# A change to a kernel

A Trainium2 kernel in Tile. Each change is traced through the code before it is run; then its result is given, and at the end why.

## The inputs

From the reference program:

~~~python
D_MODEL = 1024
BATCH = 1
SEQ = 256
DEPTH = 2
CTX_LEN = 256
GRID_W = 64
HEAD_DIM = 64
ROPE_BASE = 10000.0
EPS = 1e-6
BLOCK = 128
DIFF_HEADS = D_MODEL // (2 * HEAD_DIM)
DIFF_V_DIM = 2 * HEAD_DIM
HY_WIDTH = D_MODEL
HY_BANDS = 16
HY_EMB_DIM = 1 + 2 * HY_BANDS
HY_FF = 64
HY_FAST_DECAY = 0.3
HY_SLOW_DECAY = 1.5
HY_TARGET = 1e-2
SHORT_CONV = 3
SWA_Q_HEADS = D_MODEL // HEAD_DIM
SWA_KV_HEADS = 4
SWA_GROUP = SWA_Q_HEADS // SWA_KV_HEADS
WINDOW = 128
N_BRANCH = 3
N_EXPERTS = 16
D_EXPERT = 1024
CAPACITY_FACTOR = 2
IN_WIDTHS = (DIFF_HEADS * 2 * HEAD_DIM, DIFF_HEADS * 2 * HEAD_DIM, DIFF_HEADS * DIFF_V_DIM,
             3 * HY_WIDTH, SWA_Q_HEADS * HEAD_DIM, SWA_KV_HEADS * HEAD_DIM, SWA_KV_HEADS * HEAD_DIM,
             N_BRANCH * D_MODEL)
D_IN = sum(IN_WIDTHS)
kernel_name = "hybrid_diffattn_hyena_swa_ecmoe_dit"
_drawn_inputs = setup_inputs
def setup_inputs(seed: int = 0) -> dict:
    key = jax.random.key(seed)
    ks = jax.random.split(key, 28)
    D, L = D_MODEL, DEPTH
    def nrm(k, shape, s):
        return jax.random.normal(k, shape, jnp.float32) * s
    return {
        'x': nrm(ks[0], (BATCH, SEQ, D), 1.0),
        'c': nrm(ks[1], (BATCH, D), 1.0),
        'ctx': nrm(ks[2], (BATCH, CTX_LEN, D), 1.0),
        'c_ctx': nrm(ks[3], (D,), 1.0),
        'w_mod': nrm(ks[4], (L, D, 6 * D), 0.5 * D ** -0.5),
        'b_mod': nrm(ks[5], (L, 6 * D), 0.02),
        'norm1_g': 1.0 + nrm(ks[6], (L, D), 0.02),
        'norm2_g': 1.0 + nrm(ks[7], (L, D), 0.02),
        'w_in': nrm(ks[8], (L, D, D_IN), D ** -0.5),
        'diff_lambda': nrm(ks[9], (L, 4, HEAD_DIM), 0.1),
        'diff_subln_g': 1.0 + nrm(ks[10], (L, DIFF_V_DIM), 0.02),
        'hy_conv_w': nrm(ks[11], (L, SHORT_CONV, 3 * HY_WIDTH), SHORT_CONV ** -0.5),
        'hy_conv_b': nrm(ks[12], (L, 3 * HY_WIDTH), 0.02),
        'hy_ff_w1': nrm(ks[13], (L, HY_EMB_DIM, HY_FF), HY_EMB_DIM ** -0.5),
        'hy_ff_b1': nrm(ks[14], (L, HY_FF), 0.02),
        'hy_ff_w2': nrm(ks[15], (L, HY_FF, HY_FF), HY_FF ** -0.5),
        'hy_ff_b2': nrm(ks[16], (L, HY_FF), 0.02),
        'hy_ff_w3': nrm(ks[17], (L, HY_FF, 2 * HY_WIDTH), HY_FF ** -0.5),
        'hy_sin_freq': 1.0 + nrm(ks[18], (L, HY_FF), 0.02),
        'hy_bias': nrm(ks[19], (L, HY_WIDTH), 1.0),
        'swa_sink': nrm(ks[20], (L, SWA_Q_HEADS), 0.5),
        'w_branch': nrm(ks[21], (L, N_BRANCH, D, D), D ** -0.5),
        'w_out': nrm(ks[22], (L, D, D), D ** -0.5),
        'router_w': nrm(ks[23], (L, D, N_EXPERTS), D ** -0.5),
        'moe_w1': nrm(ks[24], (L, N_EXPERTS, D, D_EXPERT), D ** -0.5),
        'moe_w3': nrm(ks[25], (L, N_EXPERTS, D, D_EXPERT), D ** -0.5),
        'moe_w2': nrm(ks[26], (L, N_EXPERTS, D_EXPERT, D), D_EXPERT ** -0.5),
        'final_g': 1.0 + nrm(ks[27], (D,), 0.02),
    }
def setup_inputs(seed=0):
    import zlib
    import numpy as np
    out = dict(_drawn_inputs(seed))
    spreads = {}
    factors = {'norm1_g': 4.652,
     'norm2_g': 6.616,
     'diff_lambda': 6.986,
     'diff_subln_g': 64.0,
     'hy_conv_b': 4.914,
     'hy_ff_b1': 8.0,
     'hy_ff_b2': 8.0,
     'hy_sin_freq': 8.0,
     'swa_sink': 8.0,
     'final_g': 9.661}
    for name, (base, spread) in spreads.items():
        noise = np.random.default_rng([zlib.crc32(name.encode()), seed]).standard_normal(out[name].shape)
        drawn = base * np.exp(spread * noise) if base else spread * noise
        out[name] = __import__('jax').numpy.asarray(drawn.astype(out[name].dtype))
    for name, factor in factors.items():
        out[name] = (out[name] * factor).astype(out[name].dtype)
    return out
~~~

## The kernel

This version passes the check below. Parts that the changes do not touch are left out, as marked.

~~~python
import math
from collections import deque
from contextlib import ExitStack
import numpy as np
import concourse.bass as bass
import concourse.tile as tile
from concourse import mybir
from concourse._compat import with_exitstack
F32 = mybir.dt.float32
F32R = mybir.dt.float32r
BF = mybir.dt.bfloat16
I32 = mybir.dt.int32
# ... lines 13 to 16 left out
KT = 8
T = 256
L = 2
# ... lines 20 to 29 stand in the diff
EPS = 1e-6
WINDOW = 128
# ... lines 32 to 36 left out
SWAP = list(range(16, 32)) + list(range(16))
BUFS = {"a16": 7, "a8": 4, "a4": 8, "a2": 8, "a1": 3, "t": 18, "t2": 1}
def constants():
    f = np.float32
    ident = np.eye(128, dtype=f)
# ... lines 42 to 47 left out
    rc = np.stack([c, c], axis=2).reshape(T, HD).T
# ... lines 49 to 64 left out
    wl = (f(2.0 * math.pi) * np.arange(T, dtype=f)[:, None] / f(T)).astype(f)
    fb = np.linspace(1e-4, 15, 16, dtype=f)[None, :]
    a = (fb * wl).astype(np.float64)
    emb = np.concatenate([tl.astype(np.float64), np.cos(a), -np.sin(a)], axis=-1).T.astype(f)
    dl = np.abs(np.linspace(math.log(1e-2) / 0.3, math.log(1e-2) / 1.5, D, dtype=f))
    dec = np.exp((-tl * dl).astype(np.float64)).astype(f)
    return {"cst": cst, "cst2": cst2, "dft": dft, "emb": emb, "dec": dec}
class Arena:
    def __init__(self):
        self.free = []
        self.owed = 0
        self.gone, self.out = None, 0
# ... lines 77 to 90 left out
class Slot:
    def __init__(self, arena, task, slab, i):
        self.arena, self.task, self.slab, self.i = arena, task, slab, i
        self.ap = slab[:, i, :]
    def v(self, *shape):
# ... lines 96 to 99 left out
        names = "abcd"[:len(shape)]
        kw = {c: m for c, m in zip(names[1:], shape[1:])}
        return ap.rearrange(f"p ({' '.join(names)}) -> p {' '.join(names)}", **kw)
    def drop(self):
        if self.slab is self.arena.gone:
            self.arena.out -= 1
        else:
            self.arena.free.append((self.slab, self.i))
# ... lines 108 to 169 stand in the diff
        return self.arena.alloc()
    def retire(self, slab):
        ar, n = self.arena, slab.shape[1]
        while len(ar.free) - ar.owed < n:
            self.force()
        ar.retire(slab)
        while ar.out:
            self.force()
    def drain(self, group):
        while any(t.group == group for t in (*self.live, *self.wait)):
            self.force()
class Block:
    def __init__(self, srcs, hl, n, evac, pre=None):
# ... lines 183 to 189 stand in the diff
        self.pool = ctx.enter_context(tc.tile_pool(name="rot", bufs=1))
# ... lines 191 to 197 stand in the diff
    def new_arena(self, n):
        self.bg.arena = Arena()
        for _ in range(n):
# ... lines 201 to 218 stand in the diff
        self.mm(out, ah, bh, start, False)
        self.mm(out, ah, bl, False, False)
# ... lines 221 to 227 stand in the diff
    def vcopy(self, out, in_):
        self.nc.vector.tensor_copy(out, in_)
# ... lines 230 to 232 left out
    def tt(self, out, a, b, op, eng=None):
        (eng or self.nc.vector).tensor_tensor(out=out, in0=a, in1=b, op=op)
    def stt(self, out, in0, scalar, in1, op0, op1):
        self.nc.vector.scalar_tensor_tensor(out=out, in0=in0, scalar=scalar, in1=in1, op0=op0, op1=op1)
    def ts(self, out, in0, s1, s2, op0, op1=None, eng=None):
        eng = eng or self.nc.vector
# ... lines 239 to 242 left out
    def split(self, hi, lo, src, eng=None):
# ... lines 244 to 266 left out
    def setup(self, bl):
        nc, A = self.nc, self.A
# ... lines 269 to 271 left out
        self.ident = self.cst[:, 0:128]
# ... lines 273 to 275 left out
        xt = self.sb("a16", [128, 4, D], name="xtok")
# ... lines 277 to 284 left out
        self.modc = [self.keep([128, 6, KT, 2], name=f"mod{l}") for l in range(L)]
        wm = []
        for i in range(4):
            t = self.sb("a16", [128, 2, 2 * D], name="wm0")
            if i == 3:
                self.load_block(bl[0])
            sync(t, A["w_mod"][0].rearrange("(k p) n -> p k n", p=128)[:, 2 * i:2 * i + 2, 0:2 * D])
            wm += [t[:, 0], t[:, 1]]
            if i == 0:
# ... lines 294 to 300 stand in the diff
                at = {}
                for n in ("norm1_g", "norm2_g", "hy_bias", "hy_conv_b", "diff_subln_g"):
                    v = A[n].rearrange("l (k p) -> (l k) p", p=128)
                    sync(ra[r:r + v.shape[0]], v)
                    at[n] = r
                    r += v.shape[0]
                at["final_g"] = r
                sync(ra[r:r + 8], A["final_g"].rearrange("(k p) -> k p", p=128))
# ... lines 309 to 311 left out
        self.ones = self.keep([128, 128], name="ones")
# ... lines 313 to 325 left out
        xT = self.sb("a16", [128, KT, 512], name="xT")
        self.xT = xT
# ... lines 328 to 349 left out
        for l in range(L):
            def at8(n, c=8):
                return q[:, at[n] + l * c:at[n] + (l + 1) * c]
            self.prm.append(dict(bmod=q[:, 106 + 48 * l:154 + 48 * l], n1=at8("norm1_g"), n2=at8("norm2_g"),
                                 hyb=at8("hy_bias"), cb=at8("hy_conv_b", 24), subg=at8("diff_subln_g", 1),
# ... lines 355 to 371 stand in the diff
        self.make_h(rbc, 0)
        self.aff = self.keep([128, 2, 2, NE], name="aff")
# ... lines 374 to 377 left out
        self.sink = self.keep([128, 32], name="sink")
        self.nsink = self.keep([128, 32], name="nsink")
        self.wr = self.keep([128, L, KT, NE], name="wr")
# ... lines 381 to 383 left out
    def late(self, q):
        nc, A = self.nc, self.A
        dma = nc.sync.dma_start
        dma(self.spill, self.xT)
        rc = [self.sb("a2", [128, 128], name="rc") for _ in range(2)]
        for l in range(L):
            dma(rc[l][0:72], A["hy_conv_w"][l].rearrange("j (k p) -> (j k) p", p=128))
        lamr = self.sb("a2", [128, 512], name="lamr")
        dma(lamr, A["diff_lambda"].rearrange("l a d -> (l a d)").partition_broadcast(128))
        dma(self.sink, A["swa_sink"].rearrange("l h -> (l h)").partition_broadcast(128))
        dma(self.wr.rearrange("p l k e -> p (l k) e"), A["router_w"].rearrange("l (k p) e -> p (l k) e", p=128))
# ... lines 395 to 401 stand in the diff
        self.vcopy(m[:, 0:192], st2[0][:, 128:320])
        self.vcopy(m[:, 192:512], st2[1])
        self.vcopy(self.identb, self.ident)
        p = self.bank([128, 144])
        for l in range(L):
            self.tr(p[:, 72 * l:72 * l + 72], rc[l][0:72])
        self.vcopy(q[:, 202:346], p)
        lv = lamr.rearrange("p (l a d) -> p l a d", l=L, a=4)
# ... lines 410 to 419 left out
        self.extra = self.sb("a16", [128, 8, 512], name="arena")
        self.bg.arena.grow(self.extra)
        yield 0.0
    def bcast_rows(self, r, nt):
        p = self.bank([128, nt * 128], "m")
        for i in range(nt):
            dg = self.sb("a1", [128, 128], name="dg")
            self.ts(dg, self.ident, r[:, i:i + 1], None, OP.mult)
            self.mm(p[:, i * 128:(i + 1) * 128], self.ones, dg, True, True)
        return p
    def mod_load(self, l, v, k):
        t = self.sb("a4", [128, D], name="wm")
        self.nc.sync.dma_start(t, self.A["w_mod"][l, k * 128:(k + 1) * 128, v * D:(v + 1) * D])
        return t
# ... lines 434 to 440 stand in the diff
                w = raw.popleft()
                for c in range(4):
# ... lines 443 to 460 stand in the diff
        o = self.modc[l][:, v].rearrange("p (c i) s -> p c i s", i=2)
        b = self.prm[l]["bmod"][:, v * 8:(v + 1) * 8].rearrange("p (c i) -> p c i", i=2)
        for i in range(2):
            self.tt(o[:, :, i, :], p[:, i, :, 0:2], b[:, :, i, None].to_broadcast([128, 4, 2]), OP.add)
    def mod_G(self, l, v):
        g = self.prm[l]["n1" if v == 1 else "n2"]
        m = self.modc[l][:, v]
# ... lines 468 to 471 left out
        ns = 2 if l < L - 1 else 1
# ... lines 473 to 482 left out
    def dft_load(self, slots):
        for j, z in enumerate(slots):
            self.nc.sync.dma_start(z.v(2, 256), self.A["dft"][:, j])
    def dft_split(self, t, slots):
        for j, z in enumerate(slots):
            self.split(t[:, 0, j], t[:, 1, j], z.v(2, 256), self.nc.gpsimd)
        return [(t[:, 0, j], t[:, 1, j]) for j in range(len(slots))]
# ... lines 490 to 501 stand in the diff
        self.ts(n, a, 1.0 / (2.0 * math.pi), MAGIC, OP.mult, OP.add)
# ... lines 503 to 510 left out
    def filter(self, task, l):
        nc, A = self.nc, self.A
        W = 128
        slots = [self.bg.arena.alloc(task) for _ in range(4)]
        fs = [z.ap[:, i * 256:(i + 1) * 256] for z in slots for i in range(2)]
        def part(i):
            return fs[i].rearrange("p (a c) -> p a c", a=2)
        w3, dec = part(0)[0:64], part(1)
        emb, arg, rnd, z = fs[2][0:33], fs[3][0:64], fs[4][0:64], fs[7][0:64]
        w12 = fs[5][0:64, 0:128].rearrange("p (a c) -> p a c", a=2)
        def load(c0):
            nc.sync.dma_start(w3, A["hy_ff_w3"][l].rearrange("f (d c) -> f d c", d=2)[:, :, c0:c0 + W])
            nc.sync.dma_start(dec, A["dec"].rearrange("(a p) c -> p a c", p=128)[:, :, c0:c0 + W])
        nc.sync.dma_start(emb, A["emb"])
# ... lines 525 to 544 stand in the diff
                p = self.bank([128, 2, W])
# ... lines 546 to 559 stand in the diff
            self.ts(rn, pn, EPS, None, OP.add)
            nc.vector.reciprocal(rn, rn)
            nc.vector.memset(h[1][0:1, 0, :], 0.0)
            for j, op in enumerate((OP.add, OP.subtract)):
                hs = part(4 + j)
# ... lines 565 to 571 stand in the diff
                        for x in range(2):
                            self.mm(p[:, f], dft[j][x][:, tt, f * 128:(f + 1) * 128], hx[:, tt], tt == 0 and x == 0, tt == 1 and x == 1)
# ... lines 574 to 580 stand in the diff
        else:
            for z in slots:
                z.drop()
    def make_h(self, rb, l, nt=512):
        hi = self.sb("a16", [128, KT, nt], F32R, name="hhi")
        lo = self.sb("a16", [128, KT, nt], F32R, name="hlo")
        m = self.modc[l]
# ... lines 588 to 604 left out
        b.raw = self.sb("a4", [128, KT, 128], name="wraw")
        for (p, k, c), src in b.srcs:
            self.nc.sync.dma_start(b.raw[p, k, c], src)
    def split_block(self, b, eng=None):
        b.wh = self.sb("a4", [128, KT, 128], F32R, name="wh")
        b.wl = self.sb("a4", [128, KT, 128], F32R, name="wl")
# ... lines 611 to 615 left out
        b.raw = None
# ... lines 617 to 619 left out
    def run_blocks(self, bl, light, ahead=2, first=3):
        nl = ns = first
        for j, b in enumerate(bl):
# ... lines 623 to 625 left out
            while nl < len(bl) and nl - ns < (3 if j else 1):
                self.load_block(bl[nl])
                nl += 1
            if j < first:
                if j == 0:
                    for c in bl[:first]:
                        if c.pre:
                            c.pre()
# ... lines 634 to 639 stand in the diff
                continue
            if b.pre:
                b.pre()
# ... lines 643 to 654 stand in the diff
        self.nc.vector.stream_shuffle(sh, v, mask=SWAP)
# ... lines 656 to 668 left out
    def diff_task(self, l, h, q, k, vr, nq):
        return lambda task: self.diff_gen(task, l, h, q, k, vr, nq)
# ... lines 671 to 676 stand in the diff
        vr.drop()
# ... lines 678 to 684 stand in the diff
            k0, n = (0, 512) if t < 2 else (256, 256)
            P, sm, nm = [], self.tiny(2), self.tiny(2)
            for m in range(2):
                p = self.bank([128, n])
                r = slice(m * 64, m * 64 + 64)
                self.mm(p, q.ap[r, t * 128:(t + 1) * 128], k.ap[r, k0:k0 + n], True, True)
# ... lines 691 to 704 left out
        def pv(t, w):
            n, wt = w.n, w.v(w.n, 128)
            p = self.bank([128, 128])
            for i in range(n):
                self.mm(p, wt[:, i], vt[:, 4 - n + i], i == 0, i == n - 1)
            w.drop()
            self.vcopy(y[:, t], p)
# ... lines 712 to 745 stand in the diff
        self.acopy(self.Y[l, 0][:, h], p, scale=self.gsub[:, l:l + 1])
        yield 0.0
    def swa_task(self, l, g, m, q, k, t, last):
        return lambda task: self.swa_gen(task, l, g, m, q, k, t, last)
    def swa_gen(self, task, l, g, m, q, k, t, last):
        nc = self.nc
# ... lines 752 to 757 stand in the diff
            r = slice(hh * 64, hh * 64 + 64)
            qs = q.ap[r, t * 128:(t + 1) * 128]
            p = self.bank([128, n])
            if t < 2:
                self.mm(p[:, 0:256], self.identb, self.mask[:, t], True, False)
                self.mm(p[:, 0:256], qs, k[r, 0:256], False, True)
                self.mm(p[:, 256:512], qs, k[r, 256:512], True, True)
# ... lines 765 to 772 left out
            nc.scalar.activation(e, p, AF.Exp, bias=nm, accum_out=sm)
            nc.scalar.activation(es, sk, AF.Exp, bias=nm)
            self.tt(sm, sm, es, OP.add)
# ... lines 776 to 788 stand in the diff
                self.mm(p[hh * 64:hh * 64 + 64], self.svt[g][:, 4 - n + i, hh * 64:hh * 64 + 64],
                        W[hh].v(n, 128)[:, i], i == 0, i == n - 1, 2)
        for w in W:
            w.drop()
        self.vcopy(self.Y[l, 2][:, g * 4 + m, t * 128:(t + 1) * 128], p)
        yield 0.0
# ... lines 795 to 802 left out
    def hyena_gen(self, task, l, cs, u3):
        ns = 2
        nc = self.nc
        ar = self.bg.arena
# ... lines 807 to 813 stand in the diff
                self.tr(p[:, tt, s], uv[:, s, tt * 128:(tt + 1) * 128])
        uh = self.sb("a2", [128, 2, ns * 128], F32R, name="uh")
        ul = self.sb("a2", [128, 2, ns * 128], F32R, name="ul")
# ... lines 817 to 823 stand in the diff
            p = self.bank([128, 2, ns * 128])
            for ft in range(2):
                sl = slice(ft * 128, (ft + 1) * 128)
                for tt in range(2):
                    self.mm3(p[:, ft], (dh[:, tt, sl], dl[:, tt, sl]), (uh[:, tt], ul[:, tt]), tt == 0, tt == 1)
            U.append(p.rearrange("p f (s c) -> p f s c", s=ns))
# ... lines 830 to 835 left out
        Yc = []
        for (ja, jb, op) in ((0, 1, OP.subtract), (1, 0, OP.add)):
# ... lines 838 to 844 left out
            self.split(yh, yl, a)
# ... lines 846 to 852 stand in the diff
            for ft in range(2):
                for j in range(2):
                    yh, yl = Yc[j]
                    ch, cl = self.dft[2 + j]
                    self.mm3(p[:, s], (yh[:, ft, s], yl[:, ft, s]), (ch[:, ft], cl[:, ft]), n == 0, n == 3)
# ... lines 858 to 871 left out
    def mixer(self, l):
        nc, A = self.nc, self.A
        full = l < L - 1
        nq = 4 if full else 2
        nt = nq * 128
        ns = nq // 2
# ... lines 878 to 887 left out
            def f():
                if full:
                    self.Y[l, b] = self.sb("a16", [128, KT, nt], name="Y")
                elif b == 1:
                    self.Y[l, b] = self.pair[:, 1]
                else:
                    self.pair = self.sb("a16", [128, 2, KT, nt], name="Y")
                    self.Y[l, b] = self.pair[:, 0]
            return f
        def ev_q(key, n, scale):
            def f(p):
                r = self.bg.slot()
                self.acopy(r.ap[:, 0:n], p, scale=scale)
                self.rope(r.ap)
                st[key] = r
            return f
        def pre_hy():
            self.bg.drain("filter")
# ... lines 906 to 921 left out
        def diff_in():
            for h in range(NH):
                def ev_v(p, h=h):
                    vr = self.bg.slot()
# ... lines 926 to 930 left out
        def branch(b, first, group):
            def pre():
                self.bg.drain(group)
# ... lines 934 to 940 left out
                    self.yb = tuple(self.sb("a16", [128, KT, nt], F32R, name="yb") for _ in range(2))
                else:
                    t = self.sb("a16", [128, 2, KT, nt], F32R, name="yb")
# ... lines 944 to 956 left out
                        self.merged = self.sb("a16", [128, KT, nt], name="merged") if full else self.pair[:, 1]
# ... lines 958 to 973 left out
        def swa_in():
            for j in range(2):
                def ev_sv(p, j=j):
                    if j == 0:
                        self.svt = [self.sb("a2", [128, 4, 128], name="svt") for _ in range(2)]
                    vr = self.bg.slot()
# ... lines 980 to 1007 left out
        def halve(k):
            hi, lo, m = self.mg[0][:, k], self.mg[1][:, k], self.merged[:, k]
# ... lines 1010 to 1013 left out
                self.mg = tuple(self.sb("a16", [128, KT, nt], F32R, name="mg") for _ in range(2))
            else:
                t = self.sb("a16", [128, 2, KT, nt], F32R, name="mg")
                self.mg = (t[:, 0], t[:, 1])
        def reload():
            self.xT = self.sb("a16", [128, KT, 512], name="xT")
# ... lines 1020 to 1033 left out
        if full:
            ev = bl[-2].evac
# ... lines 1036 to 1042 stand in the diff
                self.bg.add("post", lambda task, j=j: self.post(l, j, nq))
                if j == 4:
                    vs = [(l, 5)]
                    self.bg.add("modA", lambda task: self.mod_run(vs, 2, 1300.0, 19000.0 if full else 11000.0))
            add(cols(A["w_out"][l], j * 128), lambda: self.mg, nt, ev_o, pre_out if j == 0 else None)
        return bl
    def post_start(self, l, nq):
        self.acc = self.bank([128, 256])
        self.ssum = self.sb("t2", [128, nq, KT], name="ssum")
        if l < L - 1:
            self.xr = [self.sb("a8", [128, nq, D], BF, name="xr") for _ in range(3)]
        else:
            t = [self.sb("a8", [128, 2, nq, D], BF, name="xr") for _ in range(2)]
            self.xr = [t[0][:, 0], t[0][:, 1], t[1][:, 0]]
# ... lines 1057 to 1063 stand in the diff
        for s in range(ns):
            self.mm(self.acc[32 * s:32 * s + NE], self.gw[l][:, s, k], xT[:, k, s * 256:(s + 1) * 256], k == 0, k == KT - 1, ns)
        xr = [x[:, :, z] for x in self.xr]
        d = self.sb("a2", [128, nq, 128], name="xd")
        sq = self.sb("a1", [128, 128], name="sq")
        for i in range(nq):
            self.nc.scalar.activation(sq, p[:, i], AF.Square, accum_out=self.ssum[:, i, k:k + 1])
# ... lines 1071 to 1082 left out
    def moe(self, l):
        nc, A = self.nc, self.A
        nq = 4 if l < L - 1 else 2
        ns = nq // 2
# ... lines 1087 to 1096 left out
        self.mw = []
        self.mused = 0
        def fill(room):
            while len(self.mw) < min(len(chunks), self.mused + room):
                i = len(self.mw)
                if l == L - 1 and i % 7 == 6:
                    t = []
                    for h in range(2):
                        w = self.sb("a8", [128, 2, D], name="mw")
                        nc.sync.dma_start(w, chunks[i][:, 2 * h:2 * h + 2])
                        t += [w[:, 0], w[:, 1]]
                else:
                    w = self.sb("a16", [128, 4, D], name="mw")
                    nc.sync.dma_start(w, chunks[i])
                    t = [w[:, k] for k in range(4)]
                self.mw.append(t)
        def body():
# ... lines 1114 to 1125 stand in the diff
            mx = self.tiny(nq)
            m3 = mx.rearrange("p (i s) -> p i s", i=2)
            nc.vector.reduce_max(m3, aff, axis=AX.X)
            mb = m3[:, :, :, None].to_broadcast([128, 2, ns, NE])
            self.tt(aff, aff, mb, OP.subtract)
            nc.scalar.activation(aff, aff, AF.Exp)
            nc.vector.reduce_sum(m3, aff, axis=AX.X)
# ... lines 1133 to 1139 stand in the diff
                self.tr(p[0:E2, i * 128:(i + 1) * 128], aff[:, i].rearrange("p s e -> p (s e)"))
            wk = self.sb("a1", [E2, 256], name="wk")
            self.vcopy(wk, p[0:E2])
            for _ in range(4):
                m8 = self.tiny(8)
                nc.vector.max(m8[0:E2], wk)
# ... lines 1146 to 1154 stand in the diff
            mt = self.mt[:, 0:2 * E2].rearrange("p (i e) -> p i e", i=2)
# ... lines 1156 to 1159 left out
            self.mm(p[:, 0], self.tri, mb16[:, 0], True, True)
# ... lines 1161 to 1167 stand in the diff
                for s in range(ns):
# ... lines 1169 to 1201 left out
            def back(g):
                p = self.bank([128, nq, 128])
                for s in range(ns):
                    for i in range(2):
                        sg = self.sb("a1", [128, 4, CAP], name="sg")
                        self.tt(sg, S[:, s, i, g * 128:(g + 1) * 128].rearrange("p (e c) -> p e c", e=4),
                                aff[:, i, s, g * 4:g * 4 + 4, None].to_broadcast([128, 4, CAP]), OP.mult)
                        self.tr(p[:, s * 2 + i], sg.rearrange("p e c -> p (e c)"))
                sgt[g] = self.sb("a2", [128, nq, 128], name="sgt")
# ... lines 1211 to 1224 stand in the diff
                    yS[g] = [self.sb("a4", [128, D], name="yS") for _ in range(ns)]
                st = lambda k: xg[g][k // 4][:, k % 4, j, :]
                w = self.mw[6 * e:6 * e + 6]
# ... lines 1228 to 1274 left out
            for e in range(NE):
# ... lines 1276 to 1290 left out
                if e == NE - 2:
                    self.bg.drain("filter")
# ... lines 1293 to 1316 left out
    def run(self):
# ... lines 1318 to 1320 left out
        for l in range(L):
# ... lines 1322 to 1325 left out
            fill, body = self.moe(l)
# ... lines 1327 to 1342 left out
def kernel(**inputs):
# ... lines 1344 to 1346 left out
    arrays, A = {}, {}
    for name, a in [(n, inputs[n]) for n in _INS] + list(constants().items()):
        a = np.ascontiguousarray(a)
        arrays[f"in_{name}_dram"] = a
        A[name] = nc.dram_tensor(f"in_{name}_dram", a.shape, mybir.dt.from_np(a.dtype), kind="ExternalInput").ap()
# ... lines 1352 to 1356 left out
~~~

## The check

Each version is built for the chip and then run in the instruction-level simulator with its race detector on. The run must end, and the outputs must be finite and agree with the reference within bounds. A version can fail by a data race, a semaphore race, a deadlock, NaN or inf, wrong values, a read of memory that it has not written, or a refusal by the build. The simulator fills memory that was never written with NaN and refuses most reads of bytes that still belong to an earlier tile. Tile gives a tile its slot at its first write; tiles of one tag take their slots in the order in which the code first writes them, while other ready work may be reordered; a deadlock over slots is found when the kernel is built. The race detector takes semaphore waits and drains, with what follows from them, as order. Queue order serves between TensorE's matmuls and transposes, except in the row-tile case below; on another engine it does not order a compute instruction's write after an earlier compute instruction's read, whatever the distance. It also counts as data races, when nothing orders them, two engines on one PSUM bank and 32-partition quadrant, reads included; two matmuls from different row tiles of one tiling mode into one bank and quadrant; and two Pool instructions in which different Q7 cores both read or both write the same 16 partitions, the cores being counted from each operand's start partition. A wait on an engine's compute instruction covers its earlier compute instructions. Most reads of SBUF or PSUM bytes last written under another tensor's name are refused, padding included.

## Change 1, to the kernel above

~~~diff
--- before.py
+++ after.py
@@ -20,10 +20,9 @@
 NE = 16
 CAP = 32
 WCUT = 4
-LAT = 1.0
-FLAT = 1.0
 WIDTH = 4
-RATE = 0.8
+BACKLOG = 4000.0
+BURST = 2
 FILTER_E = 2
 HD = 64
 NH = 8
@@ -108,62 +107,147 @@
         if self.task is not None:
             self.task.used -= 1
             self.arena.owed += 1
+class Model:
+    def __init__(self):
+        self.t = dict.fromkeys(("PE", "ACT", "DVE", "POOL", "DMA", "SP"), 0.0)
+        self.wrote, self.read = {}, {}
+        self.tags, self.birth, self.last = {}, {}, {}
+    @staticmethod
+    def keys(ap):
+        step = max(int(ap.ap[0][0]), 1)
+        lo = int(ap.offset) % step
+        hi = lo + sum((int(n) - 1) * abs(int(m)) for m, n in ap.ap[1:])
+        return [(ap.name, i) for i in range(lo // 256, hi // 256 + 1)]
+    def ready(self, aps):
+        return max((self.wrote.get(k, 0.0) for ap in aps for k in self.keys(ap)), default=0.0)
+    def tile(self, ap, tag, bufs):
+        live = self.tags.setdefault(tag, [])
+        if len(live) >= bufs:
+            old = min(live, key=lambda n: self.last.get(n, 0.0))
+            live.remove(old)
+            self.birth[ap.name] = self.last.get(old, 0.0)
+        live.append(ap.name)
+    def op(self, eng, outs, ins, cost):
+        t = max(self.t[eng], self.ready(ins) + 60.0)
+        for ap in outs:
+            t = max(t, self.birth.get(ap.name, 0.0))
+            for k in self.keys(ap):
+                t = max(t, self.wrote.get(k, 0.0), self.read.get(k, 0.0))
+        end = t + cost
+        self.t[eng] = end
+        done = end + (170.0 if eng == "PE" else 60.0)
+        for ap in outs:
+            self.last[ap.name] = max(self.last.get(ap.name, 0.0), done)
+            for k in self.keys(ap):
+                self.wrote[k] = done
+        for ap in ins:
+            self.last[ap.name] = max(self.last.get(ap.name, 0.0), done)
+            for k in self.keys(ap):
+                self.read[k] = max(self.read.get(k, 0.0), done)
+    def dma(self, out, src):
+        n = 1
+        for _, c in out.ap:
+            n *= int(c)
+        t = max(self.t["SP"], self.birth.get(out.name, 0.0))
+        for k in self.keys(out):
+            t = max(t, self.read.get(k, 0.0), self.wrote.get(k, 0.0))
+        self.t["SP"] = t
+        end = max(self.t["DMA"], t + 1400.0) + n * 4 / 360.0
+        self.t["DMA"] = end
+        self.last[out.name] = end + 600.0
+        for k in self.keys(out):
+            self.wrote[k] = end + 600.0
+class Engine:
+    def __init__(self, eng, name, model):
+        self.eng, self.name, self.model = eng, name, model
+    def __getattr__(self, attr):
+        f = getattr(self.eng, attr)
+        if not callable(f):
+            return f
+        def call(*args, **kw):
+            m = self.model
+            named = [(str(i), a) for i, a in enumerate(args)] + list(kw.items())
+            aps = [(k, a) for k, a in named if hasattr(a, "ap") and hasattr(a, "offset")]
+            outs = [a for k, a in aps if k in ("0", "out", "accum_out")]
+            ins = [a for k, a in aps if k not in ("0", "out", "accum_out")]
+            if attr == "dma_start":
+                if outs[0].name in m.birth or outs[0].name in m.last or "SB" in str(outs[0].space):
+                    m.dma(outs[0], ins[0])
+            else:
+                n = max(int(a.free_size()) if callable(a.free_size) else int(a.free_size) for _, a in aps)
+                ps = any(bass.MemoryType.PSUM in str(a.space).upper() or "PS" == str(a.space)[-2:] for _, a in aps)
+                if self.name == "ACT":
+                    cost = (51.0 if ps else 94.0) + 0.835 * n
+                elif self.name == "DVE":
+                    cost = 68.0 + (6.3 if attr == "reciprocal" else 1.042) * n + (60.0 if ps else 0.0)
+                else:
+                    cost = 150.0 + 2.1 * n
+                m.op(self.name, outs, ins, cost)
+            return f(*args, **kw)
+        return call
+class Core:
+    def __init__(self, nc, model):
+        self.tensor = nc.tensor
+        for attr, name in (("vector", "DVE"), ("scalar", "ACT"), ("gpsimd", "POOL"), ("sync", "SP")):
+            setattr(self, attr, Engine(getattr(nc, attr), name, model))
 class Task:
     def __init__(self, group, gen, need):
         self.group, self.need, self.used = group, need, 0
         self.ready = 0.0
         self.gen = gen(self)
 class Background:
-    def __init__(self, width=WIDTH, rate=RATE):
+    def __init__(self, model):
         self.wait, self.live = deque(), deque()
-        self.width, self.rate = width, rate
-        self.credit = 0.0
-        self.now = 0.0
+        self.model = model
         self.arena = None
+    @property
+    def now(self):
+        return self.model.t["PE"]
     def add(self, group, gen, need=0):
         self.wait.append(Task(group, gen, need))
     def start(self):
         ar = self.arena
-        while self.wait and len(self.live) < self.width and \
+        while self.wait and len(self.live) < WIDTH and \
                 (not self.wait[0].need or len(ar.free) - ar.owed >= self.wait[0].need):
             t = self.wait.popleft()
             if t.need:
                 ar.owed += t.need
             t.ready = self.now
             self.live.append(t)
+            self.step(t)
     def step(self, t):
-        t0 = self.now
         try:
-            t.ready = next(t.gen)
-            t.ready = self.now + t.ready * (FLAT if t.group == "filter" else LAT)
+            y = next(t.gen)
+            delay, aps = y if isinstance(y, tuple) else (0.0, y) if isinstance(y, list) else (y, [])
+            t.ready = max(self.now + delay, self.model.ready(aps))
         except StopIteration:
             assert t.used == 0
             if t.need:
                 self.arena.owed -= t.need
             self.live.remove(t)
-        self.credit -= self.now - t0
+    def busy(self):
+        m = self.model.t
+        return max(m["ACT"], m["DVE"]) > self.now + BACKLOG
     def force(self):
         self.start()
         self.step(min(self.live, key=lambda t: t.ready))
-    def pump(self, ns):
-        self.credit = min(self.credit + ns * self.rate, 3000.0)
-        self.start()
-        if self.credit > 0:
-            for t in self.live:
-                if t.ready <= self.now:
-                    self.step(t)
-                    break
-    def idle(self, ns):
-        end = self.now + ns
+    def pump(self, steps=BURST):
+        for _ in range(steps):
+            self.start()
+            if self.busy():
+                return
+            t = next((t for t in self.live if t.ready <= self.now), None)
+            if t is None:
+                return
+            self.step(t)
+    def until(self, aps):
         while True:
             self.start()
+            end = self.model.ready(aps)
             t = min(self.live, key=lambda t: t.ready, default=None)
-            if t is None or t.ready > end:
-                break
-            self.now = max(self.now, t.ready)
+            if t is None or max(t.ready, self.now) + 200.0 > end:
+                return
             self.step(t)
-        self.now = max(self.now, end)
-        self.credit = 0.0
     def slot(self):
         while len(self.arena.free) - self.arena.owed < 1:
             self.force()
@@ -183,7 +267,8 @@
         self.srcs, self.hl, self.n, self.evac, self.pre = srcs, hl, n, evac, pre
 class Kernel:
     def __init__(self, ctx, tc, A, out, dbg=None, layers=L, stop=None):
-        self.tc, self.nc, self.A, self.out, self.dbg = tc, tc.nc, A, out, dbg or {}
+        self.model = Model()
+        self.tc, self.nc, self.A, self.out, self.dbg = tc, Core(tc.nc, self.model), A, out, dbg or {}
         self.layers, self.stop = layers, stop
         self.cnt = 0
         self.one = ctx.enter_context(tc.tile_pool(name="one", bufs=1))
@@ -191,7 +276,7 @@
         self.ps = ctx.enter_context(tc.tile_pool(name="ps", bufs=1, space=bass.MemoryType.PSUM))
         self.dram = ctx.enter_context(tc.tile_pool(name="scr", bufs=1, space=bass.MemoryType.DRAM))
         ctx.enter_context(tc.manual_schedule())
-        self.bg = Background()
+        self.bg = Background(self.model)
         self.Y, self.K = {}, {}
         self.flip = 0
         self.dft = None
@@ -201,18 +286,24 @@
             self.bg.arena.grow(self.sb("a8", [128, 4, 512], name="arena"))
     def sb(self, tag, shape, dt=F32, name="w"):
         self.cnt += 1
-        return self.pool.tile(shape, dt, name=f"{name}_{self.cnt}", tag=tag, bufs=BUFS[tag])
+        t = self.pool.tile(shape, dt, name=f"{name}_{self.cnt}", tag=tag, bufs=BUFS[tag])
+        self.model.tile(t, tag, BUFS[tag])
+        return t
     def keep(self, shape, dt=F32, name="k"):
         self.cnt += 1
         return self.one.tile(shape, dt, name=f"{name}_{self.cnt}")
     def bank(self, shape, tag="b"):
         self.cnt += 1
-        return self.ps.tile(shape, F32, name=f"p_{self.cnt}", tag=tag, bufs={"b": 5, "d": 2, "m": 1}[tag])
+        n = {"b": 5, "d": 2, "m": 1}[tag]
+        t = self.ps.tile(shape, F32, name=f"p_{self.cnt}", tag=tag, bufs=n)
+        self.model.tile(t, tag, n)
+        return t
     def tiny(self, n, dt=F32):
         return self.sb("t", [128, n], dt, "t")
     def mm(self, out, lhsT, rhs, start, stop, tiles=1):
         n = int(np.prod(out.shape[1:]))
-        self.bg.now += max(56.0, n * (1.67 if lhsT.dtype == F32 else 0.42)) / tiles
+        slow = lhsT.dtype == F32R and n < 192
+        self.model.op("PE", [out], [lhsT, rhs], max(27.0, 213.0 if slow else n * (1.67 if lhsT.dtype == F32 else 0.42)) / tiles)
         self.nc.tensor.matmul(out, lhsT=lhsT, rhs=rhs, start=start, stop=stop, skip_group_check=tiles > 1)
     def mm3(self, out, a, b, start, stop):
         (ah, al), (bh, bl) = a, b
@@ -221,7 +312,7 @@
         self.mm(out, al, bh, False, stop)
     def tr(self, out, in_):
         n = in_.shape[0]
-        self.bg.now += 119.0
+        self.model.op("PE", [out], [in_], 108.0)
         self.nc.tensor.transpose(out, in_, self.ident[:n, :n])
     def acopy(self, out, in_, scale=1.0):
         self.nc.scalar.activation(out, in_, AF.Copy, scale=scale)
@@ -294,7 +385,7 @@
                 self.hyc = self.keep([64, 6], name="hyc")
                 self.new_arena(4)
                 self.bg.add("filter", lambda task: self.filter(task, 0), 4)
-                self.bg.idle(0.0)
+                self.bg.start()
             if i == 1:
                 ra, rb = self.sb("a2", [128, 128], name="ra"), self.sb("a2", [128, 128], name="rb")
                 r = 0
@@ -355,17 +446,16 @@
                                  fin=q[:, at["final_g"]:at["final_g"] + 8],
                                  cw=q[:, 202 + 72 * l:274 + 72 * l].rearrange("p (j k) -> p j k", j=3)))
         acc = [self.bank([128, 256], "d") for _ in range(2)]
-        self.bg.idle(3000.0)
         for k in range(KT):
+            self.bg.until([wm[k]])
             for v in range(2):
                 for c in range(4):
                     self.mm(acc[v][c * 32:(c + 1) * 32, :], self.sc[:, k, :], wm[k][:, v * D + c * 256:v * D + (c + 1) * 256],
                             k == 0, k == KT - 1, 4)
-            self.bg.idle(2000.0)
             if k == 4:
                 self.split_block(bl[0])
         for v in (1, 0):
-            list(self.mod_out(0, v, acc[v], 0.0))
+            list(self.mod_out(0, v, acc[v]))
         self.mod_G(0, 1)
         self.split_block(bl[1])
         self.split_block(bl[2], nc.vector)
@@ -395,7 +485,7 @@
         st2 = [self.sb("a2", [128, 320], name="st2") for _ in range(2)]
         for i in range(2):
             dma(st2[i], A["cst2"][:, i * 320:(i + 1) * 320])
-        yield 4000.0
+        yield [self.sink, self.wr, lamr, *rc, *st2]
         self.ts(self.nsink, self.sink, -1.0, None, OP.mult)
         m = self.mask.rearrange("p a b -> p (a b)")
         self.vcopy(self.tri, st2[0][:, 0:128])
@@ -434,7 +524,7 @@
     def mod_run(self, vs, depth, wait, delay=3000.0):
         todo = [(l, v, k) for l, v in vs for k in range(KT)]
         raw = deque(self.mod_load(*todo.pop(0)) for _ in range(depth))
-        yield delay
+        yield (delay, [raw[0]])
         for l, v in vs:
             acc = self.bank([128, 256], "m")
             for k in range(KT):
@@ -443,18 +533,19 @@
                     self.mm(acc[c * 32:(c + 1) * 32, :], self.sc[:, k, :], w[:, c * 256:(c + 1) * 256], k == 0, k == KT - 1, 4)
                 if todo:
                     raw.append(self.mod_load(*todo.pop(0)))
-                yield wait
-            yield from self.mod_out(l, v, acc, 1500.0)
-            yield 0.0
+                yield (wait, [raw[0]] if raw else [])
+            yield from self.mod_out(l, v, acc)
+            yield [self.modc[l][:, v]]
             if v in (1, 4):
                 self.mod_G(l, v)
             if v == 4:
+                yield [self.modc[l][:, 4]]
                 self.router_prep(l)
                 yield 0.0
-    def mod_out(self, l, v, acc, wait):
+    def mod_out(self, l, v, acc):
         m = self.sb("a1", [128, 256], name="mrow")
         self.vcopy(m, acc)
-        yield wait
+        yield [m]
         p = self.bank([128, 2, 4, 32])
         for i in range(2):
             self.tr(p[:, i].rearrange("p c j -> p (c j)"), m[:, i * 128:(i + 1) * 128])
@@ -490,12 +581,12 @@
     def transform(self, task, slots=None):
         slots = slots or [self.bg.arena.alloc(task) for _ in range(4)]
         self.dft_load(slots)
-        yield 8000.0
+        yield [z.ap for z in slots]
         t = self.sb("a16", [128, 2, 4, 2, 256], F32R, name="dfth")
         self.dft = self.dft_split(t, slots)
         for z in slots:
             z.drop()
-        yield 3000.0
+        yield [t]
     def sin_layer(self, p, l, j, a, n, z):
         f, b = self.hyc[:, l:l + 1], self.hyc[:, 2 * j + l:2 * j + l + 1]
         self.ts(a, p, b, f, OP.add, OP.mult)
@@ -525,20 +616,23 @@
         nc.sync.dma_start(w12[0:33, 0], A["hy_ff_w1"][l])
         nc.sync.dma_start(w12[:, 1], A["hy_ff_w2"][l])
         load(0)
-        yield 20000.0 if l == 0 else 45000.0
+        yield [emb, w12]
         p = self.bank([128, 256])
         self.mm(p[0:64], w12[0:33, 0], emb, True, True)
         self.sin_layer(p[0:64], l, 1, arg, rnd, z)
-        yield 7000.0
+        yield [z]
         p = self.bank([128, 256])
         self.mm(p[0:64], w12[:, 1], z, True, True)
         self.sin_layer(p[0:64], l, 2, arg, rnd, z)
-        yield 7000.0
+        yield [z]
         self.dft_load(slots[1:3])
-        yield 8000.0 if l == 0 else 40000.0
+        yield [x.ap for x in slots[1:3]]
+        while l and len(self.mw) - self.mused > 4:
+            yield 3000.0
         ft = self.sb("a16", [128, 2, 2, 2, 256], F32R, name="ft")
         dft = self.dft_split(ft, slots[1:3])
         K = self.sb("a16", [128, 2, 2, D], name="K")
+        yield [ft, w3, dec]
         for c0 in range(0, D, W):
             h = [part(2), part(3)]
             for d in range(2):
@@ -546,14 +640,14 @@
                 for tt in range(2):
                     self.mm(p[:, tt], z[:, tt * 128:(tt + 1) * 128], w3[:, d, :], True, True)
                 self.tt(h[d], p, dec, OP.mult)
-            yield 3000.0
+            ab = [part(4 + d) for d in range(2)]
+            for d in range(2):
+                nc.scalar.activation(ab[d], h[d], AF.Abs)
+            yield ab
             pn = self.bank([128, W])
             for d in range(2):
-                ab = part(4 + d)
-                nc.scalar.activation(ab, h[d], AF.Abs)
                 for tt in range(2):
-                    self.mm(pn, self.ones, ab[:, tt], d == 0 and tt == 0, d == 1 and tt == 1)
-            yield 2000.0
+                    self.mm(pn, self.ones, ab[d][:, tt], d == 0 and tt == 0, d == 1 and tt == 1)
             rn = fs[6][:, 0:W]
             if c0 + W < D:
                 load(c0 + W)
@@ -565,7 +659,7 @@
                 self.tt(hs, h[0], h[1], op)
                 hx = self.sb("a2", [128, 2, 2, W], F32R, name="hx")
                 self.split(hx[:, :, 0], hx[:, :, 1], hs, nc.gpsimd)
-                yield 3000.0
+                yield [hx]
                 p = self.bank([128, 2, 2, W])
                 for f in range(2):
                     for tt in range(2):
@@ -574,7 +668,7 @@
                 self.vcopy(hs, p[:, :, 0])
                 self.tt(hs, hs, p[:, :, 1], OP.add)
                 self.tt(K[:, j, :, c0:c0 + W], hs, rn[:, None, :].to_broadcast([128, 2, W]), OP.mult)
-                yield 0.0 if l == 0 or j == 0 else 12000.0
+                yield [w3, dec] if j else 0.0
         self.K[l] = K
         if l == 0:
             yield from self.transform(task, slots)
@@ -634,6 +728,7 @@
                     hi, lo = b.hl()
                     ps = [self.bank([128, c.n], "d" if i < 2 else "b") for i, c in enumerate(bl[:first])]
                     for k in range(KT):
+                        self.bg.until([hi[:, k], lo[:, k]])
                         for c, p in zip(bl, ps):
                             self.mm3(p, (c.wh[:, k], c.wl[:, k]), (hi[:, k, 0:c.n], lo[:, k, 0:c.n]), k == 0, k == KT - 1)
                 b.evac(ps[j])
@@ -643,12 +738,12 @@
             hi, lo = b.hl()
             p = self.bank([128, b.n], "d")
             for k in range(KT):
-                t0 = self.bg.now
+                self.bg.until([b.wh[:, k], b.wl[:, k], hi[:, k], lo[:, k]])
                 self.mm3(p, (b.wh[:, k], b.wl[:, k]), (hi[:, k, 0:b.n], lo[:, k, 0:b.n]), k == 0, k == KT - 1)
                 if k < KT - 1:
-                    self.bg.pump(self.bg.now - t0)
+                    self.bg.pump()
             b.evac(p)
-            self.bg.pump(self.bg.now - t0)
+            self.bg.pump()
     def rope(self, raw, n=256):
         v = raw[:, 0:n]
         sh = self.sb("a1", [128, n], name="sh")
@@ -671,6 +766,7 @@
     def diff_gen(self, task, l, h, q, k, vr, nq):
         nc = self.nc
         ar = self.bg.arena
+        yield [vr.ap]
         p = self.bank([128, 4, 128])
         for i in range(4):
             self.tr(p[:, i], vr.ap[:, i * 128:(i + 1) * 128])
@@ -678,7 +774,7 @@
         vs = ar.alloc(task)
         vt = vs.v(4, 128)
         self.vcopy(vt, p)
-        yield 2500.0
+        yield [q.ap, k.ap]
         y = self.sb("a2", [128, nq, 128], name="yd")
         ss = self.tiny(4)
         def scores(t):
@@ -712,34 +808,35 @@
             jk = self.sb("a1", [128, 128], name="jk")
             nc.scalar.activation(jk, y[:, t], AF.Square, accum_out=ss[:, t:t + 1])
         w0 = scores(0)
-        yield 2500.0
+        yield 0.0
         w1 = scores(1)
-        yield 2500.0
+        yield [w0.ap]
         w0 = self.turn(w0, task)
-        yield 2500.0
+        yield [w1.ap, w0.ap]
         w1 = self.turn(w1, task)
         pv(0, w0)
-        yield 2000.0
         if nq == 4:
+            yield 0.0
             w0 = scores(2)
+            yield [w1.ap]
             pv(1, w1)
-            yield 1000.0
             w1 = scores(3)
-            yield 4000.0
+            yield [w0.ap]
             w0 = self.turn(w0, task)
+            yield [w1.ap, w0.ap]
             w1 = self.turn(w1, task)
-            yield 2500.0
             pv(2, w0)
+            yield [w1.ap]
             pv(3, w1)
         else:
+            yield [w1.ap]
             pv(1, w1)
         for z in (q, k, vs):
             z.drop()
-        yield 2000.0
         r = self.tiny(4)
         self.rsqrt(r[:, :nq], ss[:, :nq], nq, 1.0 / 128)
         self.tt(y, y, r[:, :nq, None].to_broadcast([128, nq, 128]), OP.mult)
-        yield 4000.0
+        yield [y]
         p = self.bank([128, nq * 128])
         for i in range(nq):
             self.tr(p[:, i * 128:(i + 1) * 128], y[:, i])
@@ -752,6 +849,7 @@
         ar = self.bg.arena
         n = 512 if t < 2 else 256
         W = []
+        yield [q.ap, k]
         for hh in range(2):
             hd = l * 16 + g * 8 + hh * 4 + m
             sk, nsk = self.sink[:, hd:hd + 1], self.nsink[:, hd:hd + 1]
@@ -776,13 +874,13 @@
             nc.vector.reciprocal(es, sm)
             self.ts(e, e, es, None, OP.mult)
             W.append(w)
-            yield 500.0 if hh == 0 else 4000.0
+            yield 0.0 if hh == 0 else [x.ap for x in W]
         if last:
             q.drop()
         n //= 128
         for hh in range(2):
             W[hh] = self.turn(W[hh], task)
-        yield 2500.0
+        yield [x.ap for x in W]
         p = self.bank([128, 128])
         for i in range(n):
             for hh in range(2):
@@ -807,7 +905,7 @@
         x0, uv, v = [z.v(ns, 256) for z in u3]
         self.tt(uv, uv, v, OP.mult, nc.gpsimd)
         u3[2].drop()
-        yield 4000.0
+        yield [uv]
         p = self.bank([128, 2, ns, 128])
         for tt in range(2):
             for s in range(ns):
@@ -817,7 +915,7 @@
         pf = p.rearrange("p a s c -> p a (s c)")
         self.acopy(uh, pf)
         self.tt(ul, pf, uh.bitcast(F32), OP.subtract)
-        yield 2500.0
+        yield [uh, ul]
         U = []
         for j in range(2):
             dh, dl = self.dft[j]
@@ -846,7 +944,7 @@
             sa.drop()
             sb.drop()
             Yc.append((yh, yl))
-        yield 8000.0
+        yield [x for y in Yc for x in y]
         p = self.bank([128, ns, 256])
         for s in range(ns):
             n = 0
@@ -1036,7 +1134,7 @@
             bl[-2].evac = lambda p, ev=ev: (ev(p), reload())
         for j in range(KT):
             def ev_o(p, j=j):
-                self.fill(min(j + 1, 4) if full else max(1, j))
+                self.fill(min(j + 1, 4) if full else min(max(1, j), 5))
                 for s in range(ns):
                     sl = slice(s * 256, s * 256 + 256)
                     self.stt(self.xT[:, j, sl], p[:, sl], self.modc[l][:, 2, j, s:s + 1], self.xT[:, j, sl], OP.mult, OP.add)
@@ -1057,7 +1155,7 @@
     def post(self, l, k, nq):
         ns = nq // 2
         xT, z = self.xT, slice(k * 128, (k + 1) * 128)
-        yield 1500.0
+        yield [xT[:, k, 0:nq * 128]]
         p = self.bank([128, nq, 128])
         for i in range(nq):
             self.tr(p[:, i], xT[:, k, i * 128:(i + 1) * 128])
@@ -1114,12 +1212,12 @@
             self.bg.drain("post")
             xT = self.xT
             lg, r = self.lg, self.r
-            self.bg.idle(2500.0)
+            self.bg.until([lg])
             pl = [self.bank([128, 2, NE]) for _ in range(ns)]
             for s in range(ns):
                 for i in range(2):
                     z = slice(32 * s, 32 * s + NE)
-                    nc.tensor.transpose(pl[s][:, i], lg[z, i * 128:(i + 1) * 128], self.ident[z, z])
+                    self.tc.nc.tensor.transpose(pl[s][:, i], lg[z, i * 128:(i + 1) * 128], self.ident[z, z])
             aff = self.aff.rearrange("p a s e -> p (a s e)")[:, 0:nq * NE].rearrange("p (a s e) -> p a s e", a=2, s=ns)
             for t in range(nq):
                 self.stt(aff[:, t % 2, t // 2], pl[t // 2][:, t % 2], r[:, t:t + 1], self.cr[l][:, t // 2], OP.mult, OP.add)
@@ -1133,7 +1231,7 @@
             nc.vector.reciprocal(mx, mx)
             self.tt(aff, aff, mb, OP.mult)
             xr = self.xr
-            self.bg.idle(1500.0)
+            self.bg.until([aff])
             E2 = ns * NE
             p = self.bank([128, 256])
             for i in range(2):
@@ -1146,9 +1244,9 @@
                 w2 = self.sb("a1", [E2, 256], name="wk")
                 nc.vector.match_replace(w2, m8[0:E2], wk, -1.0)
                 wk = w2
-            self.bg.idle(4000.0)
             mk = self.sb("a1", [E2, 256], name="mk")
             self.ts(mk, wk, 0.0, None, OP.is_lt)
+            self.bg.until([mk])
             p = self.bank([128, 2, E2])
             for i in range(2):
                 self.tr(p[:, i], mk[:, i * 128:(i + 1) * 128])
@@ -1161,7 +1259,6 @@
             self.mm(p[:, 1], self.onesb, mb16[:, 0], True, False)
             self.mm(p[:, 1], self.tri, mb16[:, 1], False, True)
             self.stt(mt, p, 1.0, mt, OP.add, OP.mult)
-            self.bg.idle(2500.0)
             S = self.sb("a4", [128, ns, 2, 512], BF, name="S")
             xg, sgt, yS = {}, {}, {}
             def select(g):
@@ -1211,14 +1308,13 @@
                 self.vcopy(sgt[g], p)
             def prod(out, st, ws):
                 for k in range(KT):
-                    t0 = self.bg.now
                     w = ws[k // 4]
                     for c in range(NC):
                         self.mm(out[c * M:(c + 1) * M, :], st(k), w[k % 4][:, c * N:(c + 1) * N], k == 0, k == KT - 1, NC)
                     if k % 4 == 3:
                         self.mused += 1
                         fill(room)
-                    self.bg.pump((self.bg.now - t0) * 0.25)
+                    self.bg.pump(1)
             def expert(e):
                 g, j = divmod(e, 4)
                 if j == 0:
~~~

### Trace

1. Hunks in order.
- Constants: `LAT`, `FLAT`, `RATE` go; `BACKLOG`, `BURST` come.
- `Model`, `Engine`, `Core`: a clock model and a wrapper round every vector, scalar, gpsimd and sync call.
- `Background`: `start` steps a task at once; `pump` counts steps; `until` replaces `idle`.
- `Kernel.__init__`, `sb`, `bank`, `mm`, `tr`: feed the model; tags and `bufs` unchanged.
- Setup: `bg.start()`, `bg.until([wm[k]])`; tag a16, banks "d".
- `late`, `mod_run`, `mod_out`, `transform`: yields carry APs; bank "m", tags a4, a1.
- `filter`: a wait loop on `self.mw`; both Abs moved before the yield; `part(4)`, `part(5)`, `pn`.
- `run_blocks`: `until` inside both k loops; `ps` on "d", "d", "b".
- `diff_gen`, `swa_gen`, `hyena_gen`, `post`: yields moved, added or changed to carry APs; arena slots, `q`, `self.acc`.
- `ev_o`: prefetch of the last layer capped at 5; a16.
- MoE body: `until`, transpose through `self.tc.nc`, `pump(1)`.

2. `Engine.call`, non-DMA path. Every compute call on the three wrapped engines evaluates
`ps = any(bass.MemoryType.PSUM in str(a.space).upper() or "PS" == str(a.space)[-2:] for _, a in aps)`.
Python evaluates the left side of `or` first, for the first AP. The right operand of `in` is a `str`, and `x in <str>` raises `TypeError` unless `x` is a `str`. Is `bass.MemoryType.PSUM` a string? The passing code uses it only as a memory-space value: `space=bass.MemoryType.PSUM`, beside `bass.MemoryType.DRAM`. The same wrapper converts a space before every text test: `"SB" in str(outs[0].space)` and `str(a.space)[-2:]`. The left operand here alone is left unconverted. The class definition is not printed and the Trainium skill does not say. On the printed usage it is an enumeration member, and no line converts or catches it.

3. When is that line first met? `dma_start` takes the other branch, so the loads of `cst`, `xt`, `wm0` and the filter's first step (`emb`, `w12`, `load(0)`) trace cleanly. `self.tensor = nc.tensor` is unwrapped. The first compute call on `nc.vector`, `nc.scalar` or `nc.gpsimd` reaches it, inside `setup` and at the latest at `self.vcopy(m, acc)` in `mod_out`. There `aps` holds two entries, so the generator in `any` runs. This happens while tracing, before any scheduling, and does not depend on the interleaving.

4. `start` stepping at once. Can `force` reach `min(self.live)` with an empty list? Through the new step in `start`, only if a task ends on its first step. `filter`, `late`, `mod_run`, `transform`, `diff_gen`, `swa_gen`, `hyena_gen` and `post` each yield first. The task at lines 795 to 802 is left out.

5. a16 in setup, 7 slots. Live in the k loop: four `wm0` tiles, `xT`, and at most `xt`: 6. Can `ft` arrive there and overfill the tag? `dft_load(slots[1:3])` is modelled behind all four `wm0` loads, since `end = max(self.t["DMA"], t + 1400.0) + ...` serialises them. Its ready time exceeds that of `wm[7]`, so `max(t.ready, self.now) + 200.0 > end` returns for k = 0 to 7. `ft` comes after the `wm0` tiles are consumed.

6. `filter` buffers. `slots[1:3]` are `fs[2]` to `fs[5]`. `dft_split` reads them before `h = [part(2), part(3)]` and `ab = [part(4 + d) ...]` are written. For c0 = 0: `h` written, `ab[0]`, `ab[1]` written, yield, four matmuls into `pn` with start on d = 0, tt = 0. Then `hs = part(4)` and `part(5)` are overwritten after those matmuls. For c0 = 384 the same holds, with `load(512)` after the reads of `w3` and `dec`; c0 = 896 skips the load. `pn` is now read by `self.ts(rn, pn, ...)` with no yield between, so it holds a "b" bank for less time.

7. `while l and len(self.mw) - self.mused > 4: yield 3000.0`. This step issues nothing, so `now` stands still. Under `pump(1)` it returns to the expert loop and `mused` advances. Under `self.bg.drain("filter")` at e = 14 it would spin for ever if the condition still held. `room` and the use of `WCUT = 4` are left out. A hang while tracing is possible, not shown.

8. `run_blocks`, first group. `ps[2]` takes a "b" bank at its first matmul (k = 0) and holds it to its evacuation. Background steps now run between k trips and use the other 4 of 5 banks. Each `bank()` call takes a whole bank, so no foreign start flag clears the written-bits of an open group. Filter banks are read inside the step that writes them, which leaves no cycle.

9. `diff_gen`, nq = 4. Order: `scores(0)`, `scores(1)`, turn both, `pv(0)`, `scores(2)`, `pv(1)`, `scores(3)`, turn both, `pv(2)`, `pv(3)`. This is the earlier order with yields moved, so the peak of arena slots is equal. `vr.drop()` still follows the four transposes; `q`, `k`, `vs` drop after the last use.

10. `swa_gen`. Can the `last` task run `q.drop()` before an earlier task reads `q.ap` for hh = 1? After hh = 0 an earlier task has `ready = now` of that moment. The last task's ready after hh = 1 is later. `pump` takes the first ready task in `live` order and `force` the smallest `ready`, so the earlier task goes first both ways. Who writes `self.svt` first is in omitted lines.

11. `post`. `self.acc` needs k = 0 first. Ready times come from the `stt` writes of `xT[:, j]`, issued in j order on one modelled DVE clock, so they rise from j = 0 to 7. Outputs `acc[0:16]` and `acc[32:48]` lie in different 32-partition quadrants, which the Trainium skill, PSUM — Partial Sum Buffer, gives as independent groups within a bank.

12. `ev_o` and MoE body. `min(max(1, j), 5)` gives 1, 1, 2, 3, 4, 5, 5, 5, fewer a16 tiles than 7. `self.tc.nc.tensor.transpose` is the same engine object as before. The transposes from partitions 0 and 32 still go to separate banks `pl[s]`.

13. Weighing. The membership test of steps 2 and 3 is met first, in `setup`, on every schedule, and should stop the build with an exception. Behind it rank the wait loop of step 7 and slot pressure from the new interleaving, both only possible. Should the member be a string subclass, the printed data paths close and a pass is likely, the riskiest spot being step 7. The forecast is a failure at build.

Verdict before the run: the build refuses it (chance of passing: 36 in 100).

### Result

The version passed the check.

## Why change 1 passed

A near version deadlocked:

~~~text
DeadlockException: Deadlock detected!
Tile mw_3067_17783 (needed by I-17784, InstDMACopy from kernel.py::186) is waiting for a slot of tag 'a16' of pool 'rot' (bufs=7); all of that tag's slots are held by mg_2956_16962, mw_2965_17035, mw_3033_17584, mw_3041_17631, mw_3048_17676, mw_3057_17725, xT_1521_8261.
If the tiles on a line above must be live at the same time, raise bufs= for their tag or give some of them another tag.
  line 1447, in kernel: with tile.TileContext(nc) as tc:
~~~

From that version to this one:

~~~diff
--- before.py
+++ after.py
@@ -628,4 +628,6 @@
         self.dft_load(slots[1:3])
         yield [x.ap for x in slots[1:3]]
+        while l and len(self.mw) - self.mused > 4:
+            yield 3000.0
         ft = self.sb("a16", [128, 2, 2, 2, 256], F32R, name="ft")
         dft = self.dft_split(ft, slots[1:3])
@@ -1133,5 +1135,5 @@
         for j in range(KT):
             def ev_o(p, j=j):
-                self.fill(min(j + 1, 4) if full else max(1, j))
+                self.fill(min(j + 1, 4) if full else min(max(1, j), 5))
                 for s in range(ns):
                     sl = slice(s * 256, s * 256 + 256)
~~~

The place where the near version deadlocked is tag a16 (`"a16": 7`) during the last layer's `w_out` blocks. The message states the rule: a tile waits while all slots of its tag are held. It lists one `mg`, one `xT` and five `mw`, 7 in all, with a sixth `mw` waiting. A single `mg` and more than four `mw` point to the last layer.

`self.fill(... max(1, j))` asks for 6 chunks at j = 6. Chunks 0 to 5 are all a16, since only `i % 7 == 6` goes to a8. The sixth load waits for `mg`, which block 7's matmuls still read. `min(max(1, j), 5)` stops at five `mw`, so 5 + 1 + 1 = 7 fits with no slot to spare.

`max(1, j)` also stands in the earlier passing kernel. The message does not print the cycle. Likely a `mod_load` of "modA" queues on `nc.sync` behind the waiting load, and the new `until` and `pump` place its matmuls before block 7's last ones. The earlier pacing by credit likely placed them later; that was not run in isolation.

The test `bass.MemoryType.PSUM in str(a.space).upper()` did not raise: both versions got past it. The pass is a simulator result only.

On a chip. No chip run of this version is shown, and a pass in the simulator leaves that open.

The trace in hindsight. Step 2 went wrong, and step 13 rested its forecast on it; step 3 only says where the line is first met, which is true. Step 2 concluded "On the printed usage it is an enumeration member", while admitting that the class is not printed. It assumed that the member is no string. The conversions it cited, such as `str(a.space)[-2:]`, apply to `a.space` and say nothing about the constant. No printed line gives the type either way, so the point was open and could not carry a forecast. With it set aside, the trace had no shown fault.

Step 12 reached the deciding line but wrote only "fewer a16 tiles than 7". The old expression gave six a16 `mw`, the seventh chunk being a8, and the step never added `mg` and `xT`. That sum gives 8 before and exactly 7 after. Step 13 therefore ranked step 7 as riskiest. The spin feared there did not occur, since the build ended.

To carry over. When a change reorders background work round a prefetch into a rotating tag, add the prefetched tiles to the other live tiles of that tag and compare the total with `bufs`. A Python error that depends on the type of an unprinted library constant is an open point, not a finding.
